# A change to a kernel

A Trainium2 kernel in Tile for eight cores. Each change is traced through the code before it is run; then its result is given, and at the end why.

## The inputs

From the reference program:

~~~python
D_MODEL = 1024
BATCH = 1
SEQ = 512
DEPTH = 2
HEAD_DIM = 64
N_TOK_HEADS = 12
TOK_W = N_TOK_HEADS * HEAD_DIM
N_MEM_HEADS = 4
MEM_W = N_MEM_HEADS * HEAD_DIM
MIX_W = TOK_W + MEM_W
N_MEM = 256
Q_BLOCK = 128
DECAY_LORA = 64
AAA_LORA = 64
GATE_LORA = 128
RWKV_SHIFT_W = 3 * TOK_W + DECAY_LORA + AAA_LORA + GATE_LORA
RWKV_IN_W = RWKV_SHIFT_W + MEM_W
FOX_IN_W = 4 * TOK_W + N_TOK_HEADS + MEM_W
N_EXPERTS = 64
TOP_K = 6
D_EXPERT = 256
D_SHARED = 256
ROUTED_SCALE = 2.5
EXPERT_BLOCK = 128
N_FOX_LAYERS = (DEPTH + 1) // 2
N_RWKV_LAYERS = DEPTH // 2
DEEPNORM_ALPHA = (2 * DEPTH) ** 0.25
DEEPNORM_BETA = (8 * DEPTH) ** -0.25
LN_EPS = 1e-5
GN_EPS = 64e-5
kernel_name = 'hybrid_fox_rwkv7_memxattn_moe_deepnorm'
~~~

The reference program's inputs, by name, type and shape, before any split over the cores:

~~~text
x: bfloat16 [1, 512, 1024]
mem: bfloat16 [1, 256, 1024]
mem_ln_g: bfloat16 [1024]
mem_ln_b: bfloat16 [1024]
w_mem_kv: bfloat16 [1024, 512]
fox_w_in: bfloat16 [1, 1024, 3340]
fox_b_f: bfloat16 [1, 12]
rwkv_w_in: bfloat16 [1, 1024, 2816]
rwkv_mu: bfloat16 [1, 2560]
rwkv_w0: bfloat16 [1, 768]
rwkv_w2: bfloat16 [1, 64, 768]
rwkv_a0: bfloat16 [1, 768]
rwkv_a2: bfloat16 [1, 64, 768]
rwkv_g2: bfloat16 [1, 128, 768]
rwkv_k_k: bfloat16 [1, 768]
rwkv_k_a: bfloat16 [1, 768]
rwkv_r_k: bfloat16 [1, 12, 64]
rwkv_lnx_g: bfloat16 [1, 768]
rwkv_lnx_b: bfloat16 [1, 768]
w_out: bfloat16 [2, 1024, 1024]
ln1_g: bfloat16 [2, 1024]
ln1_b: bfloat16 [2, 1024]
w_router: bfloat16 [2, 1024, 64]
router_bias: bfloat16 [2, 64]
w_exp_gate: bfloat16 [2, 64, 1024, 256]
w_exp_up: bfloat16 [2, 64, 1024, 256]
w_exp_down: bfloat16 [2, 64, 256, 1024]
w_sh_gate: bfloat16 [2, 1024, 256]
w_sh_up: bfloat16 [2, 1024, 256]
w_sh_down: bfloat16 [2, 256, 1024]
ln2_g: bfloat16 [2, 1024]
ln2_b: bfloat16 [2, 1024]
~~~

## The kernel

This version passes the check below. Parts that the changes do not touch are left out, as marked.

~~~python
import numpy as np
from contextlib import ExitStack
from concourse import mybir
import concourse.bass as bass
from concourse.kernels.custom_comms import mesh
F32 = mybir.dt.float32
BF = mybir.dt.bfloat16
AL = mybir.AluOpType
AF = mybir.ActivationFunctionType
AX = mybir.AxisListType
RG = [list(range(8))]
C8 = ("core_a", "core_b", "hbm")
ALPHA = float(4 ** 0.25)
SRC = [0, 2, 3, 4, 6, 7]
SLOTS = 512
W = 96
NE = 8
_DBG = None
def input_shard_spec():
    e = (None, C8, None, None)
    return {
        "w_exp_gate": e, "w_exp_up": e, "w_exp_down": e,
        "mem": (None, C8, None),
    }
class Kern:
    def __init__(self, tc, ins, outs):
        self.tc, self.nc, self.ins, self.out = tc, tc.nc, ins, outs[0]
    def dbg(self, name, ap):
        if _DBG is None:
            return
        t = self.nc.dram_tensor("dbg_" + name, list(ap.shape), ap.dtype)
        self.nc.sync.dma_start(out=t[:], in_=ap)
        _DBG.append("dbg_" + name)
    def pst(self, shape=(128, 512), dt=F32):
        return self.ps.tile(list(shape), dt, name="pst", tag="b")
    def warm(self, n):
        for _ in range(n):
            w = self.pst()
            self.nc.tensor.matmul(w[:], lhsT=self.idb[:], rhs=self.wz[:], start=True, stop=True)
    def consts(self, pe, late):
        nc, p = self.nc, self.per
        g = nc.gpsimd
        def sel(out, in_, pattern, cm, op, fill, base=0):
            g.affine_select(out, in_, pattern=pattern, compare_op=op, fill=fill, base=base, channel_multiplier=cm)
        if not late:
            zf = pe.tile([128, 128], F32, name="zf")
            g.memset(zf[:], 0.0)
            self.idf = p.tile([128, 128], F32, name="idf")
            sel(self.idf[:], zf[:], [[-1, 128]], 1, AL.not_equal, 1.0)
            self.idb = p.tile([128, 128], BF, name="idb")
            nc.vector.tensor_copy(self.idb[:], self.idf[:])
            self.neg = p.tile([128, 128], BF, name="neg")
            sel(self.neg[:], zf[:], [[-1, 128]], 1, AL.is_ge, -1e30)
            self.wz = p.tile([128, 512], BF, name="wz")
            g.memset(self.wz[:], 0.0)
            self.mh = p.tile([128, 1], F32, name="mh")
            nc.vector.memset(self.mh[:], -0.5)
            return
        onef = pe.tile([128, 128], F32, name="onef")
        g.memset(onef[:], 1.0)
        self.U1 = p.tile([128, 128], BF, name="U1")
        sel(self.U1[:], onef[:], [[1, 128]], -1, AL.is_gt, 0.0)
        self.U0 = pe.tile([128, 128], BF, name="U0")
        sel(self.U0[:], onef[:], [[1, 128]], -1, AL.is_ge, 0.0)
        self.L1 = pe.tile([128, 128], BF, name="L1")
        sel(self.L1[:], onef[:], [[-1, 128]], 1, AL.is_gt, 0.0)
        self.oneb = p.tile([128, 128], BF, name="oneb")
        nc.vector.memset(self.oneb[:], 1.0)
        self.iota = p.tile([128, 128], BF, name="iota")
        it32 = pe.tile([128, 128], F32, name="it32")
# ... lines 71 to 73 left out
        for m in (2, 4, 8, 16, 32, 64):
            t0 = pe.tile([128, 128], BF, name="bdt%d" % m)
            sel(t0[:], onef[:], [[-m, 128 // m], [0, m]], 1, AL.is_ge, 0.0)
            t = (p if m == 64 else pe).tile([128, 128], BF, name="bd%d" % m)
# ... lines 78 to 82 left out
        while n < 128:
            t = p.tile([128, 128], BF, name="ll%d" % n)
# ... lines 85 to 89 left out
        self.bob = p.tile([128, 128], BF, name="bob")
        nc.vector.tensor_scalar(self.bob[:], bd[64][:], 1.0 / 64, None, op0=AL.mult)
        self.cen = p.tile([128, 128], BF, name="cen")
        nc.vector.tensor_tensor(self.cen[:], self.idb[:], self.bob[:], op=AL.subtract)
        self.um = p.tile([128, 2, 128], BF, name="um")
        nc.vector.tensor_scalar(self.um[:, 0], self.U1[:], -1.0, None, op0=AL.mult)
        nc.vector.tensor_copy(self.um[:, 1], self.U0[:])
        self.cst = p.tile([128, 2], F32, name="cst")
        nc.vector.memset(self.cst[:, 0:1], float(15 * np.log(2.0)))
        nc.vector.memset(self.cst[:, 1:2], 64e-5)
        self.one8 = p.tile([128, 8], F32, name="one8")
        nc.vector.memset(self.one8[:], 1.0)
        self.slotid = p.tile([128, 4], F32, name="slotid")
        g.iota(self.slotid[:], [[128, 4]], base=0, channel_multiplier=1, allow_small_or_imprecise_dtypes=True)
        self.sel4 = p.tile([128, 4, 64], BF, name="sel4")
        self.selt = p.tile([128, 16], BF, name="selt")
# ... lines 106 to 112 left out
    def layer_norm(self, pool, x, gb, n, out, w=1024):
        nc = self.nc
        st = pool.tile([n, 2, 6], F32, name="lnst", tag="lnst")
        for i in range(2):
            nc.vector.bn_stats(st[:, i], x[:, i * 512:(i + 1) * 512])
        mv = pool.tile([n, 2], F32, name="lnmv", tag="lnmv")
        nc.vector.bn_aggr(mv[:], st[:].rearrange("p a b -> p (a b)"))
        rs = pool.tile([n, 2], F32, name="lnrs", tag="lnrs")
# ... lines 121 to 127 left out
    def load_gb(self, gv, bv, n, name):
        nc = self.nc
        t = self.per.tile([n, 2, 1024], BF, name=name, tag="gb", bufs=2)
        self.gated(t[:, 0], gv.partition_broadcast(n))
        self.gated(t[:, 1], bv.partition_broadcast(n))
        return t
    def build(self):
        tc, nc, ins = self.tc, self.nc, self.ins
# ... lines 136 to 142 left out
        self.xm = self.per.tile([64, 1024], F32, name="xm")
        with tc.sbuf_pool(name="m0", bufs=1) as m0:
            with tc.sbuf_pool(name="mE", bufs=1) as mE:
# ... lines 146 to 150 left out
                self.rwkv_loads()
            with tc.sbuf_pool(name="mL", bufs=1, reuse_waits="tile") as mL:
                self.fox_b(mL)
        self.dbg("xm1", self.xm[:])
# ... lines 155 to 160 left out
    def gated(self, out, in_):
        d = self.nc.sync.dma_start(out=out, in_=in_)
        if len(self.wq) >= 2:
            self.tc.add_manual_dep(d.ins, self.wq[-2].ins.name, mybir.DependencyInfo(mybir.DependencyClass.Sync, mybir.DependencyReason.DATA), reason="load depth")
        self.wq.append(d)
        return d
    def mix0_loads(self, p, pe):
        nc, ins = self.nc, self.ins
        hp = self.hp
        q, a = nc.sync, nc.scalar
        self.xnat = pe.tile([128, 4, 1024], BF, name="xnat")
        xd = ins["x"][0].rearrange("(j p) f -> p j f", p=128)
        w = ins["fox_w_in"][0]
        self.wf = p.tile([128, 8, 4, 128], BF, name="wfox")
        self.mem = pe.tile([32, 1024], BF, name="memx")
        self.memgb = pe.tile([32, 2, 1024], BF, name="memgb")
        self.wkv = pe.tile([128, 8, 512], BF, name="wkv")
        self.wfl = p.tile([128, 8, 64], BF, name="wfl")
        nc.vector.memset(self.wfl[:], 0.0)
        self.bf = p.tile([64, 1], BF, name="bfb")
        nc.vector.memset(self.bf[:], 0.0)
        self.xown = p.tile([64, 1024], BF, name="xown")
        self.wqm = self.per.tile([128, 8, 256], BF, name="wqm", tag="wqm")
        self.wo = self.per.tile([128, 8, 1024], BF, name="wo", tag="wo")
# ... lines 185 to 201 left out
    def load_experts(self, L):
        nc, ins = self.nc, self.ins
        wsh = self.per.tile([128, 8, 2, 256], BF, name="wsh", tag="wsh")
        wsd = self.per.tile([128, 2, 1024], BF, name="wsd", tag="wsd")
        wr = self.per.tile([128, 8, 64], BF, name="wr", tag="wr")
        rb = self.per.tile([64, 64], BF, name="rb", tag="rb")
# ... lines 208 to 217 left out
        for e in range(NE):
            if L == 1 and e == 5:
                self.gb2n = self.load_gb(ins["ln2_g"][1], ins["ln2_b"][1], 64, "gb21")
            wg = self.wp.tile([128, 8, 256], BF, name="wg", tag="wg")
            wu = self.wp.tile([128, 8, 256], BF, name="wu", tag="wu")
            wd = self.wp.tile([128, 2, 1024], BF, name="wd", tag="wd")
# ... lines 224 to 228 left out
    def late_loads(self):
        pass
    def hilo(self, ps, hi, lo):
        nc = self.nc
        nc.scalar.activation(hi, ps, AF.Copy)
        nc.vector.tensor_tensor(lo, ps, hi, op=AL.subtract)
    def mem_kv(self, p):
        nc, tc = self.nc, self.tc
        mf = p.tile([32, 1024], F32, name="memf", tag="memf")
        nc.vector.tensor_copy(mf[:], self.mem[:])
        self.layer_norm(p, mf[:], self.memgb, 32, mf[:])
        mT = p.tile([128, 8, 2, 32], BF, name="mT")
        kts = p.tile([128, 2, 32], F32, name="kts")
        vs = p.tile([32, 256], F32, name="vs")
        self.kTm = self.per.tile([128, 2, 256], F32, name="kTm")
        self.vm = self.per.tile([128, 2, 256], F32, name="vm")
        def one():
            pt = self.pst([128, 8, 32])
            for k in range(8):
                nc.tensor.transpose(pt[:, k], mf[:, k * 128:(k + 1) * 128], self.idf[0:32, 0:32])
            self.hilo(pt[:], mT[:, :, 0], mT[:, :, 1])
        def two():
            for m in range(2):
# ... lines 252 to 254 left out
                nc.scalar.activation(kts[:, m], pk[:, 0], AF.Copy)
                nc.vector.tensor_tensor(kts[:, m], kts[:, m], pk[:, 1], op=AL.add)
            pv = self.pst([32, 256])
            for k in range(8):
                for s in range(2):
                    nc.tensor.matmul(pv[:], lhsT=mT[:, k, s], rhs=self.wkv[:, k, 256:512], start=(k == 0 and s == 0), stop=(k == 7 and s == 1))
            nc.scalar.activation(vs[:], pv[:], AF.Copy)
            with tc.collective(replica_groups=RG, shared_outs=[self.kTm[:], self.vm[:]], sems=2) as cc:
                i0 = cc.remote_dma_broadcast_einops(self.kTm[:], kts[:], remote_sem=cc.sems[0], repeat="R p m f -> S p m (R f)")
                i1 = cc.remote_dma_broadcast_einops(self.vm[:], vs[:], remote_sem=cc.sems[1], repeat="R (p j) f -> S (R p) j f", sizes=dict(p=16, j=2))
# ... lines 265 to 267 left out
    def mem_q(self, p, xTo, hl):
        nc = self.nc
        qT = p.tile([128, 2, 64], F32, name="qTm", tag="qTm")
        for m in range(2):
            pq = self.pst([128, 64 * hl])
            for k in range(8):
                nc.tensor.matmul(pq[:], lhsT=self.wqm[:, k, m * 128:(m + 1) * 128], rhs=xTo[:, k], start=(k == 0), stop=(k == 7))
            nc.scalar.activation(qT[:, m], pq[:, 0:64], AF.Copy, scale=0.125)
            if hl == 2:
                nc.vector.scalar_tensor_tensor(qT[:, m], pq[:, 64:128], 0.125, qT[:, m], op0=AL.mult, op1=AL.add)
        return qT
    def mem_units(self, p, qT, mo):
        nc = self.nc
        def unit(h):
            b = (h % 2) * 64
            d = {}
            def A():
                s = self.pst([64, 256])
                nc.tensor.matmul(s[:], lhsT=qT[b:b + 64, h // 2], rhs=self.kTm[b:b + 64, h // 2], start=True, stop=True)
                nm = p.tile([64, 2], F32, name="mnm", tag="mnm", bufs=3)
                nc.vector.reduce_max(nm[:, 0:1], s[:], axis=AX.X, negate=True)
                pp = p.tile([64, 256], F32, name="mpp", tag="mpp", bufs=2)
                nc.scalar.activation(pp[:], s[:], AF.Exp, bias=nm[:, 0:1], accum_out=nm[:, 1:2])
                d["nm"], d["pp"] = nm, pp
            def C():
                pT = self.pst([128, 2, 64])
                ppv = d["pp"][:].rearrange("q (m j) -> q j m", j=2)
                for j in range(2):
                    nc.tensor.transpose(pT[:, j], ppv[:, j], self.idf[0:64, 0:64])
                d["pTs"] = p.tile([128, 2, 64], F32, name="mpT", tag="mpT", bufs=2)
                nc.vector.tensor_copy(d["pTs"][:], pT[:])
                nc.vector.reciprocal(d["nm"][:, 1:2], d["nm"][:, 1:2])
            def D():
                o = self.pst([64, 64])
                for j in range(2):
                    nc.tensor.matmul(o[:], lhsT=d["pTs"][:, j], rhs=self.vm[:, j, h * 64:(h + 1) * 64], start=(j == 0), stop=(j == 1))
                nc.scalar.activation(mo[:, h * 64:(h + 1) * 64], o[:], AF.Copy, scale=d["nm"][:, 1:2])
            return A, C, D
        return [unit(h) for h in range(4)]
    def mem_out(self, p, mo, nh=2):
        nc = self.nc
        pt = self.pst([128, 2, 64])
        for m in range(2):
            nc.tensor.transpose(pt[:, m], mo[:, m * 128:(m + 1) * 128], self.idf[0:64, 0:64])
        if nh == 1:
            mx = p.tile([128, 2, 64], BF, name="memx_h")
            nc.vector.tensor_copy(mx[:], pt[:])
            return mx
        mx = p.tile([128, 2, 2, 64], BF, name="memx_hl")
        self.hilo(pt[:], mx[:, :, 0], mx[:, :, 1])
        return mx[:].rearrange("p m a t -> p m (a t)")
    def skew(self, us):
        for t in range(len(us) + 2):
            for st in range(3):
                if 0 <= t - st < len(us):
                    us[t - st][st]()
    def send_mix(self, p, mixs, nh=2):
        mr = p.tile([128, 8, 64 * nh], BF, name="mixr")
        src = mixs[:].rearrange("p s a t -> p s (a t)") if nh == 2 else mixs[:]
        mesh.tile_mesh_alltoall_device(self.tc, mr[:], src, replica_groups=RG)
        return mr
    def out_proj(self, p, mr, mx, gb, nh=2, tx="xa"):
        nc = self.nc
        xa = p.tile([64, 1024], F32, name="xa", tag=tx)
        pos = [self.pst([64 * nh, 512]), self.pst([64 * nh, 512])]
        kt = [(mx[:, 0], 6), (mx[:, 1], 7)] + [(mr[:, SRC[i]], i) for i in range(6)]
        for hf in range(2):
            sl = slice(hf * 512, (hf + 1) * 512)
            for i, (l, k) in enumerate(kt):
                nc.tensor.matmul(pos[hf][:], lhsT=l, rhs=self.wo[:, k, sl], start=(i == 0), stop=(i == 7))
            nc.vector.scalar_tensor_tensor(xa[:, sl], self.xm[:, sl], ALPHA, pos[hf][0:64], op0=AL.mult, op1=AL.add)
            if nh == 2:
                nc.vector.tensor_tensor(xa[:, sl], xa[:, sl], pos[hf][64:128], op=AL.add)
        self.layer_norm(p, xa[:], gb, 64, self.xm[:])
    def fox_a(self, p, pe):
        nc = self.nc
        E = mybir.EngineType
        kv1, kv2 = self.mem_kv(pe)
        nc.scalar.preload_act_table_set("natural_log_exp_and_others")
        xT = p.tile([128, 8, 512], BF, name="xT")
        xTo = p.tile([128, 8, 64], BF, name="xTo")
        qa = [p.tile([128, 512], F32, name="qa%d" % h) for h in range(2)]
        ka = [p.tile([128, 512], F32, name="ka%d" % h) for h in range(2)]
# ... lines 351 to 354 left out
        bff = p.tile([64, 1], F32, name="bff")
        nc.vector.tensor_copy(bff[:], self.bf[:])
        nc.gpsimd.tensor_copy(self.xm[:], self.xown[:])
        with self.tc.manual_schedule(engines={E.PE}):
            kv1()
            for j in range(4):
                pt = self.pst([128, 8, 128], BF)
                for k in range(8):
                    nc.tensor.transpose(pt[:, k], self.xnat[:, j, k * 128:(k + 1) * 128], self.idb[:])
                nc.vector.tensor_copy(xT[:, 0:4, j * 128:(j + 1) * 128], pt[:, 0:4])
                nc.scalar.activation(xT[:, 4:8, j * 128:(j + 1) * 128], pt[:, 4:8], AF.Copy)
            kv2()
            pf = self.pst([64, 512])
            for k in range(8):
                nc.tensor.matmul(pf[:], lhsT=self.wfl[:, k], rhs=xT[:, k], start=(k == 0), stop=(k == 7))
            az = pe.tile([64, 512], F32, name="az")
            nc.scalar.activation(az[:], pf[:], AF.Abs, bias=bff[:])
            nc.scalar.activation(az[:], az[:], AF.Exp, scale=-1.0)
            nc.scalar.activation(az[:], az[:], AF.Ln, bias=1.0)
            mz = pe.tile([64, 512], F32, name="mz")
            nc.vector.tensor_scalar(mz[:], pf[:], bff[:], 0.0, op0=AL.add, op1=AL.min)
            nc.vector.tensor_tensor(mz[:], mz[:], az[:], op=AL.subtract)
            nc.vector.memset(az[:], 1.0)
            cc = pe.tile([64, 512], F32, name="cc", tag="memf")
            nc.vector.tensor_tensor_scan(cc[:], az[:], mz[:], 0.0, op0=AL.mult, op1=AL.add)
            for i, (dst, sc) in enumerate(((qa, 0.125), (ka, 1.0))):
                pq = self.pst()
                for k in range(8):
                    nc.tensor.matmul(pq[:], lhsT=self.wf[:, k, i], rhs=xT[:, k], start=(k == 0), stop=(k == 7))
                nc.scalar.activation(dst[0][0:64], pq[0:64], AF.Copy, scale=sc)
                nc.vector.tensor_scalar(dst[1][0:64], pq[64:128], sc, None, op0=AL.mult)
            for h in range(2):
                nc.vector.tensor_scalar(ka[h][64:65], cc[32 * h:32 * h + 1], -1.0, None, op0=AL.mult)
            vn = p.tile([128, 4, 128], F32, name="vn")
            og = p.tile([128, 4, 128], F32, name="og")
            for j in range(4):
                pv = self.pst([128, 256])
                for k in range(8):
                    nc.tensor.matmul(pv[:], lhsT=xT[:, k, j * 128:(j + 1) * 128], rhs=self.wf[:, k, 2:4].rearrange("p a f -> p (a f)"), start=(k == 0), stop=(k == 7))
                nc.vector.tensor_copy(vn[:, j], pv[:, 0:128])
                nc.scalar.activation(og[:, j], pv[:, 128:256], AF.Tanh, scale=0.5)
            nc.vector.tensor_scalar(og[:], og[:], 0.5, 0.5, op0=AL.mult, op1=AL.add)
            pt = self.pst([128, 8, 64], BF)
            for k in range(8):
# ... lines 399 to 401 left out
    def fox_b(self, p):
        nc, tc = self.nc, self.tc
        qa, ka, vn, og, xTo = self.fo
        mixs = p.tile([128, 8, 2, 64], BF, name="mixs")
        oall = p.tile([128, 4, 128], F32, name="oall")
        gb = self.gb10
        def unit(qb, h):
            n = (qb + 1) * 128
            d = {}
            def A():
                s = self.pst()
                nc.tensor.matmul(s[:, 0:n], lhsT=qa[h][:, qb * 128:qb * 128 + 128], rhs=ka[h][:, 0:n], start=True, stop=False)
                nc.tensor.matmul(s[:, n - 128:n], lhsT=self.idb[:], rhs=self.neg[:], start=False, stop=True)
                nm = p.tile([128, 2], F32, name="nm", tag="nm", bufs=4)
                nc.vector.reduce_max(nm[:, 0:1], s[:, 0:n], axis=AX.X, negate=True)
                pp = p.tile([128, 512], F32, name="pp", tag="pp", bufs=2)
                nc.scalar.activation(pp[:, 0:n], s[:, 0:n], AF.Exp, bias=nm[:, 0:1], accum_out=nm[:, 1:2])
                d["nm"], d["pp"] = nm, pp
            def C():
                pT = self.pst()
                for b in range(qb + 1):
                    nc.tensor.transpose(pT[:, b * 128:(b + 1) * 128], d["pp"][:, b * 128:(b + 1) * 128], self.idf[:])
                pTs = p.tile([128, 512], F32, name="pTs", tag="pTs", bufs=3)
                m = (n // 256) * 128
                if m:
                    nc.scalar.activation(pTs[:, 0:m], pT[:, 0:m], AF.Copy)
                nc.vector.tensor_copy(pTs[:, m:n], pT[:, m:n])
                nc.vector.reciprocal(d["nm"][:, 1:2], d["nm"][:, 1:2])
                d["pTs"] = pTs
            def D():
                o = self.pst([128, 64])
                for b in range(qb + 1):
                    nc.tensor.matmul(o[:], lhsT=d["pTs"][:, b * 128:(b + 1) * 128], rhs=vn[:, b, h * 64:(h + 1) * 64], start=(b == 0), stop=(b == qb))
                nc.vector.scalar_tensor_tensor(oall[:, qb, h * 64:(h + 1) * 64], o[:], d["nm"][:, 1:2], og[:, qb, h * 64:(h + 1) * 64], op0=AL.mult, op1=AL.mult)
            def E():
                if h:
                    pt = self.pst([128, 128])
                    nc.tensor.transpose(pt[:], oall[:, qb], self.idf[:])
                    ptv = pt[:].rearrange("p (s t) -> p s t", s=2)
                    self.hilo(ptv, mixs[:, 2 * qb:2 * qb + 2, 0], mixs[:, 2 * qb:2 * qb + 2, 1])
                    if qb == 0:
                        d["mr"] = self.send_mix(p, mixs)
            return A, C, D, E, d
        us = [unit(qb, h) for qb in (3, 2, 1, 0) for h in range(2)]
        E = mybir.EngineType
        with tc.manual_schedule(engines={E.PE, E.Activation, E.DVE}):
            qT = self.mem_q(p, xTo, 1)
            mo = p.tile([64, 256], F32, name="mo", tag="mo")
            mu = self.mem_units(p, qT, mo)
            allu = us + [u + (None, None) for u in mu]
            for t in range(len(allu) + 3):
                for st in range(4):
                    if 0 <= t - st < len(allu) and allu[t - st][st] is not None:
                        allu[t - st][st]()
            mx = self.mem_out(p, mo)
            self.out_proj(p, us[-1][4]["mr"], mx, gb)
    def split_T(self, p, tag):
        nc = self.nc
        xt = p.tile([128, 2, 8, 64], BF, name="xhl", tag=tag)
        pt = self.pst([128, 8, 64])
        for k in range(8):
            nc.tensor.transpose(pt[:, k], self.xm[:, k * 128:(k + 1) * 128], self.idf[0:64, 0:64])
        self.hilo(pt[:], xt[:, 0], xt[:, 1])
        return xt
    def moe(self, L):
        tc, nc, ins = self.tc, self.nc, self.ins
        wsh, wsd, wr, rb = self.wm
        we = self.we
        V, S, T = nc.vector, nc.scalar, nc.tensor
        E = mybir.EngineType
        gb2 = self.gb2
        with tc.sbuf_pool(name="moe%d" % L, bufs=1, reuse_waits="tile") as p:
            xs = p.tile([64, 1024], BF, name="xs")
            S.activation(xs[:], self.xm[:], AF.Copy)
            xa = p.tile([128, 4, 1024], BF, name="xall")
            ga = p.tile([128, 4, 128], BF, name="gall")
            es3 = ExitStack()
            cc = es3.enter_context(tc.collective(replica_groups=RG, shared_outs=[xa[:], ga[:]], sems=2))
            i0 = cc.remote_dma_broadcast_einops(xa[:], xs[:], remote_sem=cc.sems[0], repeat="R (p j) f -> S (R p) j f", sizes=dict(p=16, j=4))
            P = p.tile([128, 4, SLOTS + W], BF, name="P")
            YT = p.tile([128, 8, SLOTS + W], BF, name="YT")
            xt = self.split_T(p, "xhl")
            pl = self.pst([64, 64])
            for k in range(8):
                for v in range(2):
                    T.matmul(pl[:], lhsT=xt[:, v, k], rhs=wr[:, k], start=(k == 0 and v == 0), stop=(k == 7 and v == 1))
            sc = p.tile([64, 64], F32, name="sc")
            S.activation(sc[:], pl[:], AF.Tanh, scale=0.5)
            V.tensor_scalar(sc[:], sc[:], 0.5, 0.5, op0=AL.mult, op1=AL.add)
            sb = p.tile([64, 64], F32, name="sb")
            V.tensor_tensor(sb[:], sc[:], rb[:], op=AL.add)
            m8 = p.tile([64, 8], F32, name="m8")
            V.max(m8[:], sb[:])
            gs1 = p.tile([64, 2], F32, name="gs1")
# ... lines 496 to 499 left out
            gm = p.tile([64, 128], BF, name="gm")
# ... lines 501 to 505 left out
            es3.close()
            nc.gpsimd.memset(YT[:], 0.0)
            V.memset(P[:], 0.0)
            ph = self.pst([128, 4, 64])
            for m in range(4):
                for k in range(8):
                    T.matmul(ph[:, m], lhsT=wsh[:, k, m // 2, (m % 2) * 128:(m % 2) * 128 + 128], rhs=xt[:, 0, k], start=(k == 0), stop=(k == 7))
            hs0 = p.tile([128, 2, 64], F32, name="hs0")
            S.activation(hs0[:], ph[:, 0:2], AF.Silu)
            hsh = p.tile([128, 2, 64], BF, name="hsh")
            V.tensor_tensor(hsh[:], hs0[:], ph[:, 2:4], op=AL.mult)
            xb = p.tile([64, 1024], F32, name="xb")
            for hf in range(2):
                po = self.pst([64, 512])
                c = slice(hf * 512, (hf + 1) * 512)
                for m in range(2):
                    T.matmul(po[:], lhsT=hsh[:, m], rhs=wsd[:, m, c], start=(m == 0), stop=(m == 1))
                V.scalar_tensor_tensor(xb[:, c], self.xm[:, c], ALPHA, po[:], op0=AL.mult, op1=AL.add)
            pidv = V.partition_id()
            Gh = p.tile([128, 4, 8, 2], BF, name="Gh")
            for v in range(2):
                V.tensor_copy(Gh[:, :, :, v], ga[:, :, bass.ds(pidv * 8 + 64 * v, 8)])
            M = p.tile([128, 4, 8], BF, name="M")
            V.tensor_scalar(M[:], Gh[:, :, :, 0], 0.0, None, op0=AL.is_gt)
            pt = self.pst([128, 8])
            for j in range(4):
                T.matmul(pt[:], lhsT=self.oneb[:], rhs=M[:, j], start=(j == 0), stop=(j == 3))
            pr = self.pst([128, 4, 8])
            T.matmul(pr[:], lhsT=self.U1[:], rhs=M[:], start=True, stop=False)
            for j in range(3):
                T.matmul(pr[:, j + 1:4], lhsT=self.oneb[:], rhs=M[:, j:j + 1].to_broadcast([128, 3 - j, 8]), start=False, stop=(j == 2))
            sb9 = p.tile([128, 9], F32, name="sb9")
            V.memset(sb9[:, 0:1], 0.0)
            V.tensor_tensor_scan(sb9[:, 1:9], self.one8[:], pt[:], 0.0, op0=AL.mult, op1=AL.add)
            oi = p.tile([1, 8], mybir.dt.int32, name="oi")
            V.tensor_scalar(oi[:], sb9[0:1, 1:9], float(SLOTS), None, op0=AL.min)
            _, st = nc.values_load_multi_w_load_instructions(oi[0:1, 0:7], engines=[E.PE, E.DVE, E.Activation], min_val=0, max_val=SLOTS, skip_runtime_bounds_check_because="clamped to SLOTS above")
            off = [0] + list(st)
            ov = p.tile([1, 4], F32, name="ov")
            V.reduce_max(ov[:, 0:1], pt[0:1], axis=AX.X)
            V.tensor_scalar(ov[:, 1:2], sb9[0:1, 8:9], float(SLOTS), None, op0=AL.is_gt)
            fi = p.tile([1, 1], mybir.dt.int32, name="fi")
            V.scalar_tensor_tensor(fi[:], ov[:, 0:1], float(W), ov[:, 1:2], op0=AL.is_gt, op1=AL.max)
            flag = nc.values_load(fi[:], engines=[E.PE, E.DVE, E.Activation, E.Pool], min_val=0, max_val=1, skip_runtime_bounds_check_because="a comparison result")
            rk = p.tile([128, 4, 8], BF, name="rank")
            rf = p.tile([128, 4, 8], F32, name="rankf")
            V.scalar_tensor_tensor(rf[:], pr[:], -999.0, M[:], op0=AL.add, op1=AL.mult)
            V.tensor_scalar(rk[:], rf[:], 999.0, None, op0=AL.add)
            for e in range(NE):
                V.tensor_tensor(P[:, :, bass.ds(off[e], W)], self.iota[:, 0:W].unsqueeze(1).to_broadcast([128, 4, W]), rk[:, :, e:e + 1].to_broadcast([128, 4, W]), op=AL.is_equal)
            XgT = p.tile([128, 8, SLOTS + W], BF, name="XgT")
            V.memset(XgT[:, :, SLOTS:SLOTS + W], 0.0)
            PT = p.tile([128, 4, 4, 128], BF, name="PT")
            y = p.tile([128, 4, 1024], BF, name="y")
            gsl = p.tile([128, 4], F32, name="gsl")
            part = p.tile([128, 4, 1024], BF, name="part", tag="XgT")
            rc = p.tile([128, 4, 1024], BF, name="rc", tag="xall")
            with tc.manual_schedule(engines={E.PE, E.Activation, E.DVE}):
                self.warm(10)
                for k in range(8):
                    pg = self.pst()
                    for j in range(4):
                        T.matmul(pg[:], lhsT=xa[:, j, k * 128:(k + 1) * 128], rhs=P[:, j, 0:SLOTS], start=(j == 0), stop=(j == 3))
                    if k % 2:
                        V.tensor_copy(XgT[:, k, 0:SLOTS], pg[:])
                    else:
                        S.activation(XgT[:, k, 0:SLOTS], pg[:], AF.Copy)
                hts = {}
                def gate_up(e):
                    wg, wu, wd = we[e]
                    pe = self.pst([128, 4, W])
                    for m in range(4):
                        w = (wg, wu)[m // 2]
                        for k in range(8):
                            T.matmul(pe[:, m], lhsT=w[:, k, (m % 2) * 128:(m % 2) * 128 + 128], rhs=XgT[:, k, bass.ds(off[e], W)], start=(k == 0), stop=(k == 7))
                    sg = p.tile([128, 2, W], F32, name="sg", tag="sg", bufs=2)
                    S.activation(sg[:], pe[:, 0:2], AF.Silu)
                    hT = p.tile([128, 2, W], BF, name="hT", tag="hT", bufs=2)
                    V.tensor_tensor(hT[:], sg[:], pe[:, 2:4], op=AL.mult)
                    hts[e] = hT
                def down(e):
                    wd = we[e][2]
                    hT = hts[e]
                    for hf in range(2):
                        py = self.pst([128, 4, W])
                        for b in range(4):
                            for m in range(2):
                                T.matmul(py[:, b], lhsT=wd[:, m, (hf * 4 + b) * 128:(hf * 4 + b) * 128 + 128], rhs=hT[:, m], start=(m == 0), stop=(m == 1))
                        dst = YT[:, hf * 4:hf * 4 + 4, bass.ds(off[e], W)]
                        if hf:
                            V.tensor_copy(dst, py[:])
                        else:
                            S.activation(dst, py[:], AF.Copy)
                def slot_T(s):
                    pp = self.pst([128, 4, 128], BF)
                    for j in range(4):
                        T.transpose(pp[:, j], P[:, j, s * 128:(s + 1) * 128], self.idb[:])
                    V.tensor_copy(PT[:, s], pp[:])
                def slot_gates():
                    pgs = self.pst([128, 4, 8, 2])
                    for s in range(4):
                        for j in range(4):
                            T.matmul(pgs[:, s], lhsT=P[:, j, s * 128:(s + 1) * 128], rhs=Gh[:, j], start=(j == 0), stop=(j == 3))
                    ge = p.tile([128, 4, 9], F32, name="ge")
                    V.tensor_tensor(ge[:], self.slotid[:].unsqueeze(2).to_broadcast([128, 4, 9]), sb9[:].unsqueeze(1).to_broadcast([128, 4, 9]), op=AL.is_ge)
                    mk = p.tile([128, 4, 8], F32, name="mk")
                    V.tensor_tensor(mk[:], ge[:, :, 0:8], ge[:, :, 1:9], op=AL.subtract)
                    gv = p.tile([128, 4, 8, 2], F32, name="gv")
                    V.tensor_tensor(gv[:], pgs[:], mk[:].unsqueeze(3).to_broadcast([128, 4, 8, 2]), op=AL.mult)
                    V.tensor_reduce(gsl[:], gv[:].rearrange("p s e v -> p s (e v)"), axis=AX.X, op=AL.add)
                for e in range(NE):
                    gate_up(e)
                    if e:
                        down(e - 1)
                    if 1 <= e <= 4:
                        slot_T(e - 1)
                    if e == 5:
                        slot_gates()
                down(NE - 1)
                for s in range(4):
                    pp = self.pst([128, 8, 128], BF)
                    for b in range(8):
                        T.transpose(pp[:, b], YT[:, b, s * 128:(s + 1) * 128], self.idb[:])
                    if s % 2:
                        V.tensor_scalar(y[:, s], pp[:].rearrange("p b f -> p (b f)"), gsl[:, s:s + 1], None, op0=AL.mult)
                    else:
                        S.activation(y[:, s], pp[:].rearrange("p b f -> p (b f)"), AF.Copy, scale=gsl[:, s:s + 1])
                self.warm(4)
            with tc.If(flag > 0):
                self.dense(L, p, xa, Gh, XgT, y, PT)
            with tc.manual_schedule(engines={E.PE, E.Activation, E.DVE}):
                for j in range(4):
                    for hf in range(2):
                        po = self.pst()
                        for s in range(4):
                            T.matmul(po[:], lhsT=PT[:, s, j], rhs=y[:, s, hf * 512:(hf + 1) * 512], start=(s == 0), stop=(s == 3))
                        dst = part[:, j, hf * 512:(hf + 1) * 512]
                        if hf:
                            V.tensor_copy(dst, po[:])
                        else:
                            S.activation(dst, po[:], AF.Copy)
            with tc.collective(replica_groups=RG, shared_outs=[rc[:]], sems=2) as cc:
                for c in range(2):
                    inc = cc.remote_dma_broadcast_einops(rc[:, 2 * c:2 * c + 2], part[:, 2 * c:2 * c + 2], remote_sem=cc.sems[c], rearrange="R (S p) j f -> S (R p) j f", sizes=dict(p=16))
                for c in range(2):
                    cc.wait_inc(cc.sems[c], inc, acquire=[rc[:, 2 * c:2 * c + 2]])
            if L == 0:
                self.rwkv_prep()
                self.load_experts(1)
            pos = [self.pst([64, 512]), self.pst([64, 512])]
            for j in range(4):
                for hf in range(2):
                    T.matmul(pos[hf][:], lhsT=self.sel4[:, j], rhs=rc[:, j, hf * 512:(hf + 1) * 512], start=(j == 0), stop=(j == 3))
            for hf in range(2):
                c = slice(hf * 512, (hf + 1) * 512)
                V.tensor_tensor(xb[:, c], xb[:, c], pos[hf][:], op=AL.add)
            if L == 0:
                self.layer_norm(p, xb[:], gb2, 64, self.xm[:])
            else:
                self.final(p, xb, lambda o: self.layer_norm(p, xb[:], gb2, 64, o))
    def dense(self, L, p, xa, Gh, XgT, y, PT):
        nc, ins = self.nc, self.ins
        V, S, T = nc.vector, nc.scalar, nc.tensor
        q = nc.gpsimd
        xT = XgT[:, :, 0:512]
        for j in range(4):
            pt = self.pst([128, 8, 128], BF)
            for k in range(8):
                T.transpose(pt[:, k], xa[:, j, k * 128:(k + 1) * 128], self.idb[:])
            V.tensor_copy(xT[:, :, j * 128:(j + 1) * 128], pt[:])
        gt = p.tile([128, 4, 8], F32, name="gt")
        V.tensor_tensor(gt[:], Gh[:, :, :, 0], Gh[:, :, :, 1], op=AL.add)
        D = p.tile([128, 4, 512], F32, name="D", tag="YT")
        for hf in range(2):
            c = slice(hf * 512, (hf + 1) * 512)
            for e in range(NE):
                sg = p.tile([128, 2, 512], F32, name="dsg", tag="P")
                hT = p.tile([128, 2, 512], BF, name="dh", tag="xs")
                for i, nm in enumerate(("w_exp_gate", "w_exp_up")):
                    w = p.tile([128, 8, 256], BF, name="dw", tag="dw")
                    q.dma_start(out=w[:], in_=ins[nm][L, e].rearrange("(k p) f -> p k f", p=128))
                    for m in range(2):
                        ph = self.pst()
                        for k in range(8):
                            T.matmul(ph[:], lhsT=w[:, k, m * 128:m * 128 + 128], rhs=xT[:, k], start=(k == 0), stop=(k == 7))
                        if i:
                            V.tensor_tensor(hT[:, m], sg[:, m], ph[:], op=AL.mult)
                        else:
                            S.activation(sg[:, m], ph[:], AF.Silu)
                wd = p.tile([128, 2, 512], BF, name="dwd", tag="xhl")
                q.dma_start(out=wd[:], in_=ins["w_exp_down"][L, e].rearrange("(k p) f -> p k f", p=128)[:, :, c])
                for j in range(4):
                    po = self.pst()
                    for m in range(2):
                        T.matmul(po[:], lhsT=hT[:, m, j * 128:(j + 1) * 128], rhs=wd[:, m], start=(m == 0), stop=(m == 1))
                    if e == 0:
                        V.tensor_scalar(D[:, j], po[:], gt[:, j, e:e + 1], None, op0=AL.mult)
                    else:
                        V.scalar_tensor_tensor(D[:, j], po[:], gt[:, j, e:e + 1], D[:, j], op0=AL.mult, op1=AL.add)
            V.tensor_copy(y[:, :, c], D[:])
        V.memset(PT[:], 0.0)
        for j in range(4):
            V.tensor_copy(PT[:, j, j], self.idb[:])
    def rwkv_loads(self):
        nc, ins = self.nc, self.ins
        q = nc.sync
        hp = self.hp
        p = self.per
        w = ins["rwkv_w_in"][0]
        self.rw = p.tile([128, 8, 5, 128], BF, name="rww")
        for i in range(3):
            self.gated(out=self.rw[:, :, i], in_=w[:, bass.ds(hp * 128 + i * 768, 128)].rearrange("(k p) f -> p k f", p=128))
        self.gated(out=self.rw[:, :, 3:5], in_=w[:, 2304:2560].rearrange("(k p) (a f) -> p k a f", p=128, a=2))
        self.wqm1 = p.tile([128, 8, 256], BF, name="wqm1", tag="wqm")
        self.gated(out=self.wqm1[:], in_=w[:, 2560:2816].rearrange("(k p) f -> p k f", p=128))
        self.wo1 = p.tile([128, 8, 1024], BF, name="wo1", tag="wo")
        self.gated(out=self.wo1[:], in_=ins["w_out"][1].rearrange("(k p) f -> p k f", p=128))
        self.prow = p.tile([16, 128], BF, name="prow")
        nc.vector.memset(self.prow[:], 0.0)
        d = bass.ds(hp * 128, 128)
        mu = ins["rwkv_mu"]
        rows = [mu[:, bass.ds(hp * 128 + i * 768, 128)] for i in range(3)] + [mu[:, 2304:2432], mu[:, 2432:2560]]
        rows += [ins[n][:, d] for n in ("rwkv_w0", "rwkv_a0", "rwkv_k_k", "rwkv_k_a")]
        rows += [ins["rwkv_r_k"][0].rearrange("h d -> (h d)").unsqueeze(0)[:, d]]
        rows += [ins[n][:, d] for n in ("rwkv_lnx_g", "rwkv_lnx_b")]
        for i, r in enumerate(rows):
            q.dma_start(out=self.prow[i:i + 1, :], in_=r)
        self.wlo = p.tile([128, 2, 128], BF, name="wlo")
# ... lines 734 to 737 left out
    def rwkv_prep(self):
        nc, p = self.nc, self.per
        V, T = nc.vector, nc.tensor
        pp = self.pst([128, 16], BF)
        T.transpose(pp[:], self.prow[:], self.idb[0:16, 0:16])
        pr = self.pr = p.tile([128, 16], F32, name="pr")
        V.tensor_copy(pr[:], pp[:])
        om = self.om = p.tile([128, 8], F32, name="om")
        V.tensor_scalar(om[:, 0:5], pr[:, 0:5], -1.0, 1.0, op0=AL.mult, op1=AL.add)
        V.tensor_scalar(om[:, 5:7], pr[:, 5:7], 0.5, None, op0=AL.mult)
        V.tensor_scalar(om[:, 7:8], pr[:, 8:9], -1.0, 1.0, op0=AL.mult, op1=AL.add)
        self.rkb = p.tile([128, 128], BF, name="rkb")
        V.tensor_scalar(self.rkb[:], self.bo[:], pr[:, 9:10], None, op0=AL.mult)
        self.rst = p.tile([128, 512], BF, name="rst")
        V.memset(self.rst[:], 1.0)
        V.memset(self.rst[:].rearrange("p (c t) -> p c t", c=4)[:, :, 0:1], 0.0)
    def rwkv(self):
        tc, nc = self.tc, self.nc
        E = mybir.EngineType
        V, S, T, G = nc.vector, nc.scalar, nc.tensor, nc.gpsimd
# ... lines 758 to 760 left out
        with tc.sbuf_pool(name="rw", bufs=1, reuse_waits="tile") as p:
            def b5(nm, dt=BF, tag=None):
                return p.tile([128, 512], dt, name=nm, tag=tag or nm)
            xt = p.tile([128, 8, 64], BF, name="xt")
# ... lines 765 to 769 left out
            X = p.tile([128, 8, 8, 64], BF, name="X2T")
            mesh.tile_mesh_allgather_device(tc, X[:], xt[:], "R p k t -> S p R k t", replica_groups=RG)
            def zeroed(hd):
                t = p.tile([128, 4, 128], BF, name="Ps", tag="Ps%d" % hd, bufs=3)
                G.memset(t[:], 0.0)
                return t
            Ps = {(n, hd): zeroed(hd) for n in (1, 2, 4) for hd in range(2)}
            h = {}
            ar = p.tile([128, 2, 512], BF, name="ar")
            Ab = {(i, hd): p.tile([128, 4, 128], BF, name="Ab%d%d" % (i, hd)) for i in range(2) for hd in range(2)}
            Ak = {(i, hd): p.tile([128, 4, 128], BF, name="Ak%d%d" % (i, hd)) for i in range(2) for hd in range(2)}
            Tm = [p.tile([128, 4, 128], BF, name="Tm%d" % i) for i in range(2)]
            TT = [p.tile([128, 4, 128], BF, name="TT%d" % i) for i in range(2)]
# ... lines 783 to 785 left out
            rz = [p.tile([128, 4, 2, 64], BF, name="rz%d" % i) for i in range(2)]
            hs = [slice(0, 64), slice(64, 128)]
            def proj(i, nm):
                ph = self.pst()
                for k in range(8):
                    T.matmul(ph[:], lhsT=self.rw[:, k, i], rhs=X[:, :, k], start=(k == 0), stop=(k == 7))
                t = h[nm] = b5("h_" + nm, BF if nm in ("wa", "v") else F32)
                S.activation(t[:], ph[:], AF.Copy, scale=om[:, i:i + 1])
                V.scalar_tensor_tensor(t[:, 1:512], ph[:, 0:511], pr[:, i:i + 1], t[:, 1:512], op0=AL.mult, op1=AL.add)
            with tc.manual_schedule(engines={E.PE, E.Activation}):
                qT = self.mem_q(p, xt, 1)
                mo = p.tile([64, 256], F32, name="mo")
                us = self.mem_units(p, qT, mo)
                def mstep(t):
                    for st in range(3):
                        if 0 <= t - st < 4:
                            us[t - st][st]()
# ... lines 803 to 808 left out
                proj(4, "gd")
                sg = b5("sgb")
                S.activation(sg[:], h["gd"][:], AF.Tanh, scale=0.5)
                V.tensor_scalar(sg[:], sg[:], 0.5, 0.5, op0=AL.mult, op1=AL.add)
                pw, pa = self.pst(), self.pst()
                T.matmul(pw[:], lhsT=self.wlo[0:64, 0], rhs=h["wa"][0:64], start=True, stop=True)
# ... lines 815 to 819 left out
                cw = -0.5 * 0.6065306597126334
                V.tensor_scalar(lw[:], lw[:], cw, cw, op0=AL.mult, op1=AL.add)
                lc = b5("lc", F32)
                V.tensor_tensor_scan(lc[:], self.rst[:], lw[:], 0.0, op0=AL.mult, op1=AL.add)
                lcv = lc[:].rearrange(C4, c=4)
                cs = p.tile([128, 4, 4], F32, name="cs")
                V.tensor_copy(cs[:, 0], lcv[:, :, 63])
                V.tensor_copy(cs[:, 1], lcv[:, :, 127])
                V.tensor_tensor(cs[:, 2], cs[:, 1], cs[:, 0], op=AL.subtract)
                V.tensor_scalar(cs[:, 3], cs[:, 0], -1.0, None, op0=AL.mult)
                V.tensor_tensor(lcv, lcv, cs[:, 0].unsqueeze(2).to_broadcast([128, 4, 128]), op=AL.subtract)
                V.tensor_scalar(a[:], a[:], 0.5, 0.5, op0=AL.mult, op1=AL.add)
                mstep(3)
                proj(1, "k")
                kq = b5("kq")
                S.activation(kq[:], h["k"][:], AF.Square, scale=pr[:, 7:8])
                ce = p.tile([128, 4, 4], F32, name="ce")
                S.activation(ce[:], cs[:], AF.Exp)
                Ex = p.tile([128, 4, 130], F32, name="Ex")
# ... lines 839 to 846 left out
                nr = b5("nr", F32, "lw")
                V.tensor_scalar(nr[:], pn[:], 1e-24, None, op0=AL.max)
                nrb = b5("nrb", F32, "h_gd")
                S.activation(nr[:], nr[:], AF.Ln, scale=float(2 ** 30))
# ... lines 851 to 853 left out
                kk, k2 = b5("kk", F32), b5("k2", F32)
                V.tensor_scalar(kk[:], h["k"][:], pr[:, 7:8], None, op0=AL.mult)
                V.tensor_scalar(k2[:], a[:], pr[:, 8:9], om[:, 7:8], op0=AL.mult, op1=AL.add)
                V.tensor_tensor(k2[:], k2[:], h["k"][:], op=AL.mult)
                proj(2, "v")
                pg = self.pst()
                T.matmul(pg[:], lhsT=self.wlo[:, 1], rhs=sg[:], start=True, stop=True)
                g = b5("g", F32)
                S.activation(g[:], pg[:], AF.Copy)
# ... lines 863 to 866 left out
                V.tensor_tensor(ar[:, 0].rearrange(C4, c=4), kk[:].rearrange(C4, c=4), Ex[:, :, 0:128], op=AL.mult)
                def intra(src, i, dst, dve, only=None):
                    for hd in ((0, 1) if only is None else (only,)):
                        pA = self.pst([128, 4, 128])
                        for c in range(4):
                            cc = slice(c * 128, c * 128 + 128)
                            T.matmul(pA[:, c], lhsT=src[hs[hd], cc], rhs=ar[hs[hd], i, cc], start=True, stop=True)
                        m = self.um[:, i:i + 1].to_broadcast([128, 4, 128])
                        if dve:
                            V.tensor_tensor(dst[i, hd][:], pA[:], m, op=AL.mult)
                        else:
                            S.activation(dst[i, hd][:], pA[:], AF.Copy)
                            G.tensor_tensor(dst[i, hd][:], dst[i, hd][:], m, op=AL.mult)
                def tok(src, dst, sc=1.0):
                    pt = self.pst([128, 4, 128], BF)
                    for c in range(4):
                        T.transpose(pt[:, c], src[:, c * 128:(c + 1) * 128], self.idb[:])
                    return pt
# ... lines 885 to 888 left out
                late = p.tile([128, 8, 512], BF, name="late", tag="X2T")
# ... lines 890 to 895 left out
                def fill(i):
                    if i == 0:
                        intra(kt, 0, Ak, False, 0)
                        pt = tok(ar[:, 0], None)
                        for hd in range(2):
                            S.activation(rz[hd][:, :, 0], pt[:, :, hs[hd]], AF.Copy, scale=-1.0)
# ... lines 902 to 966 left out
                DG = p.tile([128, 3, 128], BF, name="DG")
                GT = p.tile([128, 3, 128], BF, name="GT")
                St, Sm = {}, {}
                def state(c, pS):
                    St[c + 1] = p.tile([128, 128], BF, name="St%d" % c)
                    Sm[c + 1] = p.tile([128, 128], BF, name="Sm%d" % c)
                    if c < 2:
                        V.tensor_tensor(St[c + 1][:], pS[:], self.bo[:], op=AL.mult)
                    V.scalar_tensor_tensor(Sm[c + 1][:], pS[:], ce[:, 0, c + 1:c + 2], self.bo[:], op0=AL.mult, op1=AL.mult)
                def hmm(c, last):
                    pS = self.pst([128, 128])
                    T.matmul(pS[:], lhsT=kN[:, c], rhs=vN[:, c], start=True, stop=False)
                    T.matmul(pS[:], lhsT=bN[:, c], rhs=Q[:, c], start=False, stop=last)
                    return pS
# ... lines 981 to 985 left out
                for c in (1, 2):
                    G.tensor_scalar(DG[:, c], self.idb[:], ce[:, 1, c:c + 1], None, op0=AL.mult)
                    V.scalar_tensor_tensor(GT[:, c], pGs[:, c - 1], ce[:, 0, c:c + 1], self.bo[:], op0=AL.mult, op1=AL.mult)
                pS1, pS2 = hmm(1, False), hmm(2, False)
# ... lines 990 to 1001 left out
                mixs = p.tile([128, 8, 64], BF, name="mixs")
# ... lines 1003 to 1031 left out
    def final(self, p, xb, mv_fn):
        tc, nc = self.tc, self.nc
        xo = p.tile([64, 8, 2, 512], BF, name="xo", tag="xall")
        xf = p.tile([64, 2, 512], BF, name="xf", tag="xs")
        ov = self.out[0].rearrange("(r p) (h f) -> p r h f", p=64, h=2)
        with tc.collective(replica_groups=RG, shared_outs=[xo[:]], sems=2) as cc:
            mv_fn(xf[:].rearrange("p h f -> p (h f)"))
            inc = [cc.remote_dma_broadcast_einops(xo[:, :, h], xf[:, h], remote_sem=cc.sems[h], repeat="R p f -> S p R f") for h in range(2)]
            for h in range(2):
                cc.wait_inc(cc.sems[h], inc[h], acquire=[xo[:, :, h]])
        for h in range(2):
            nc.sync.dma_start(out=ov[:, :, h], in_=xo[:, :, h])
def kernel(tc, ins, outs):
    with ExitStack() as es:
        k = Kern(tc, ins, outs)
        k.es = es
        k.build()
~~~

## The check

Each version is built for the chip and then run in the instruction-level simulator with its race detector on. The run must end, and the outputs must be finite and agree with the reference within bounds. A version can fail by a data race, a semaphore race, a deadlock, NaN or inf, wrong values, a read of memory that it has not written, or a refusal by the build. The simulator fills memory that was never written with NaN and refuses most reads of bytes that still belong to an earlier tile. Tile gives a tile its slot at its first write; tiles of one tag take their slots in the order in which the code first writes them, while other ready work may be reordered; a deadlock over slots is found when the kernel is built.

## Change 1, to the kernel above

~~~diff
--- before.py
+++ after.py
@@ -546,7 +546,7 @@
             V.tensor_scalar(ov[:, 1:2], sb9[0:1, 8:9], float(SLOTS), None, op0=AL.is_gt)
             fi = p.tile([1, 1], mybir.dt.int32, name="fi")
             V.scalar_tensor_tensor(fi[:], ov[:, 0:1], float(W), ov[:, 1:2], op0=AL.is_gt, op1=AL.max)
-            flag = nc.values_load(fi[:], engines=[E.PE, E.DVE, E.Activation, E.Pool], min_val=0, max_val=1, skip_runtime_bounds_check_because="a comparison result")
+            flag = nc.values_load(fi[:], engines=[E.PE, E.DVE, E.Activation, E.Pool, E.SP], min_val=0, max_val=1, skip_runtime_bounds_check_because="a comparison result")
             rk = p.tile([128, 4, 8], BF, name="rank")
             rf = p.tile([128, 4, 8], F32, name="rankf")
             V.scalar_tensor_tensor(rf[:], pr[:], -999.0, M[:], op0=AL.add, op1=AL.mult)
@@ -558,8 +558,6 @@
             PT = p.tile([128, 4, 4, 128], BF, name="PT")
             y = p.tile([128, 4, 1024], BF, name="y")
             gsl = p.tile([128, 4], F32, name="gsl")
-            part = p.tile([128, 4, 1024], BF, name="part", tag="XgT")
-            rc = p.tile([128, 4, 1024], BF, name="rc", tag="xall")
             with tc.manual_schedule(engines={E.PE, E.Activation, E.DVE}):
                 self.warm(10)
                 for k in range(8):
@@ -633,6 +631,8 @@
                 self.warm(4)
             with tc.If(flag > 0):
                 self.dense(L, p, xa, Gh, XgT, y, PT)
+            part = p.tile([128, 4, 1024], BF, name="part", tag="XgT")
+            rc = p.tile([128, 4, 1024], BF, name="rc", tag="xall")
             with tc.manual_schedule(engines={E.PE, E.Activation, E.DVE}):
                 for j in range(4):
                     for hf in range(2):
@@ -673,17 +673,20 @@
             for k in range(8):
                 T.transpose(pt[:, k], xa[:, j, k * 128:(k + 1) * 128], self.idb[:])
             V.tensor_copy(xT[:, :, j * 128:(j + 1) * 128], pt[:])
-        gt = p.tile([128, 4, 8], F32, name="gt")
-        V.tensor_tensor(gt[:], Gh[:, :, :, 0], Gh[:, :, :, 1], op=AL.add)
+        gt = p.tile([128, 8, 4], F32, name="gt")
+        V.tensor_tensor(gt[:], Gh[:, :, :, 0].rearrange("p j e -> p e j"), Gh[:, :, :, 1].rearrange("p j e -> p e j"), op=AL.add)
         D = p.tile([128, 4, 512], F32, name="D", tag="YT")
         for hf in range(2):
             c = slice(hf * 512, (hf + 1) * 512)
-            for e in range(NE):
+            V.memset(D[:], 0.0)
+            with self.tc.For_i(0, NE) as e:
                 sg = p.tile([128, 2, 512], F32, name="dsg", tag="P")
                 hT = p.tile([128, 2, 512], BF, name="dh", tag="xs")
+                ge = p.tile([128, 4], F32, name="dge")
+                V.tensor_copy(ge[:], gt[:, bass.ds(e, 1)])
                 for i, nm in enumerate(("w_exp_gate", "w_exp_up")):
                     w = p.tile([128, 8, 256], BF, name="dw", tag="dw")
-                    q.dma_start(out=w[:], in_=ins[nm][L, e].rearrange("(k p) f -> p k f", p=128))
+                    q.dma_start(out=w[:], in_=ins[nm][L][bass.ds(e, 1)].rearrange("o (k p) f -> p (o k) f", p=128))
                     for m in range(2):
                         ph = self.pst()
                         for k in range(8):
@@ -692,16 +695,13 @@
                             V.tensor_tensor(hT[:, m], sg[:, m], ph[:], op=AL.mult)
                         else:
                             S.activation(sg[:, m], ph[:], AF.Silu)
-                wd = p.tile([128, 2, 512], BF, name="dwd", tag="xhl")
-                q.dma_start(out=wd[:], in_=ins["w_exp_down"][L, e].rearrange("(k p) f -> p k f", p=128)[:, :, c])
+                wd = p.tile([128, 2, 512], BF, name="dwd")
+                q.dma_start(out=wd[:], in_=ins["w_exp_down"][L][bass.ds(e, 1)].rearrange("o (k p) f -> p (o k) f", p=128)[:, :, c])
                 for j in range(4):
                     po = self.pst()
                     for m in range(2):
-                        T.matmul(po[:], lhsT=hT[:, m, j * 128:(j + 1) * 128], rhs=wd[:, m], start=(m == 0), stop=(m == 1))
-                    if e == 0:
-                        V.tensor_scalar(D[:, j], po[:], gt[:, j, e:e + 1], None, op0=AL.mult)
-                    else:
-                        V.scalar_tensor_tensor(D[:, j], po[:], gt[:, j, e:e + 1], D[:, j], op0=AL.mult, op1=AL.add)
+                        T.matmul(po[:], lhsT=hT[:, m, j * 128:j * 128 + 128], rhs=wd[:, m], start=(m == 0), stop=(m == 1))
+                    V.scalar_tensor_tensor(D[:, j], po[:], ge[:, j:j + 1], D[:, j], op0=AL.mult, op1=AL.add)
             V.tensor_copy(y[:, :, c], D[:])
         V.memset(PT[:], 0.0)
         for j in range(4):
~~~

### Trace

1. The hunks, in order.
 - `flag` is now loaded on `E.SP` too.
 - `part` (tag `XgT`) and `rc` (tag `xall`) move from before the manual schedule to after the `tc.If`.
 - `gt` changes from [128,4,8] to [128,8,4], written through rearranged views of `Gh`.
 - `V.memset(D[:], 0.0)` is added for each `hf`.
 - The Python loop over experts becomes `self.tc.For_i(0, NE)`. A new tile `dge` [128,4] F32 gets a copy of row `e` of `gt`.
 - The two weight loads take `bass.ds(e, 1)` and a folded `o` axis. `dwd` leaves tag `xhl` for its own tag.
 - The matmul slice is respelled. The `e == 0` branch goes and the accumulate form is always used, with scalar `ge[:, j:j + 1]`.

2. Which engines enter the branch? The body uses PE (`T.matmul`), DVE, Activation (`S.activation`) and Pool (`q = nc.gpsimd`). By default the back edge of a dynamic Tile loop drains and joins all five engines. With the old list, SP would not hold the condition while the others met SP in a barrier inside a conditional. The added `E.SP` gives SP the same `fi` value, so the five agree. `fi` is written by `V.scalar_tensor_tensor(fi[:], ...)` before the load. Cores may disagree on `flag`, but the barrier lies within one core. This closes on the new engine list.

3. Can SP's wait for `fi` form a cycle? `fi` depends on `ov`, hence on `pt`, `M`, `Gh` and `ga`. `ga` arrives by a collective whose `es3.close()` is above. Expert loads on SP could at worst wait for earlier weights' readers on PE, and those wait for `off` and arithmetic, not for SP to pass the branch. `self.load_experts(1)` comes after the If. Part of `load_experts` is left out; the printed lines show no edge back from SP to `fi`.

4. Do moved `part` and `rc` change slots? A tile takes its slot at its first write. `part` is first written by `dst = part[:, j, ...]` and `rc` at the collective below it, both after the If in both versions. `XgT` is written and read in `dense` as `xT`, and `xa` is read there by the transposes; both uses precede the new tiles in code order. Could a peer that skips `dense` write `rc` over `xa` here? `rc` is in `shared_outs`, and a collective's ready signals are what peers wait for; `rc`'s slot needs `xa`'s readers done, the dense ones included. The move leaves that intact.

5. `gt` by hand. `Gh[:, :, :, 0]` is [128,4,8] with element steps 16 and 2; rearranged it is [128,8,4] with steps 2 and 16. Output [128,8,4], both inputs [128,8,4]; `gt[p,e,j] = Gh[p,j,e,0] + Gh[p,j,e,1]`. The partition axis stays first and both inputs start at partition 0. Before, `gt[:, j, e]` was the multiplier; now `ge[:, j]` is `gt[:, e, j]`, the same value. `gt` is 128 B in either layout.

6. `V.tensor_copy(ge[:], gt[:, bass.ds(e, 1)])`: output [128,4], input [128,1,4], four elements per partition each. Is the extra unit axis a refusal? The hardware operand is a start address with step and count pairs, so a unit count moves nothing. A register offset on a DVE operand already occurs in `ga[:, :, bass.ds(pidv * 8 + 64 * v, 8)]`. For e = 0, 3, 7 the offsets are 0, 12, 28 and the last element is 31 of 32. Whether the builder compares ranks is not shown; this stays a risk of the build, not a finding.

7. The weight loads. `ins["w_exp_gate"][L][bass.ds(e, 1)]` is [1,1024,256]; `"o (k p) f -> p (o k) f"` gives [128,8,256], matching `w`. `o` has size 1, so `(o k)` is one step. For down, [1,256,1024] gives [128,2,1024], cut by `c` to [128,2,512], matching `dwd`. e reaches 7 of the 8 local experts (64 over eight cores). The DMA is issued by Pool, which runs the loop and holds `e`. Dim 0 on the SBUF side is the 128 partitions, and later dims stay inside the row.

8. Accumulation. Trip e = 0: `D` holds zeros from the memset, so the first `scalar_tensor_tensor` gives `po * ge + 0`, equal to the old `tensor_scalar`. Trip 3 adds to trips 0 to 2; trip 7 completes. Then `V.tensor_copy(y[:, :, c], D[:])` reads it, and the second `hf` clears `D` again on the same engine after that read. `D` is written before the loop, so no trip reads unwritten bytes. The scalar `ge` is read after a DVE write; the Trainium skill's page on VectorE warns that the DRAIN after every DVE op does not make a same-engine read safe when a scalar operand follows its producer. Tile tracks this dependence, and matmuls and a PSUM wait sit between as well.

9. Buffers across the back edge. `dw` is written twice per trip, for gate and then up; the second write waits for the eight-step matmuls of both `m`. At e = 0 to 1, the next load of `dw` follows the drain and all-engine barrier, so the reads of trip 0 are done. The same barrier covers `dsg`, `dh`, `dge` and `dwd`. `dsg` is 4096 B in the `P` slot of 4·608·2 = 4864 B, and P's last reads are in `slot_T` and `slot_gates` and the gather, before the If. `dh` is 2048 B in `xs`, also 64-partition 2048 B. `D` is 8192 B in `YT`'s 9728 B.

10. PSUM: per trip four `ph` and four `po`, each [128,512] F32, one 2 KiB bank. Every one is drained within its trip: `ph` by Silu or the multiply, `po` by the accumulate. Each group starts with `start=(k == 0)` or `start=(m == 0)`, so no bits carry over a trip.

11. Space: `dwd` adds 2·512·2 = 2048 B per partition and `dge` 16 B before padding. The full total cannot be formed because the pool lines are left out. `For_i(0, NE)` omits the step; the printed text does not say whether it has a default.

12. Weighing. No race, no cycle and no wrong index follows from the printed lines. The riskiest new access is the reload of single-slot `dw` by Pool in trip e+1 against PE's reads in trip e, closed by the loop's drain and barrier with all five engines inside the branch. What remains are build questions: the unit axis in the copy to `ge`, the default step, and 2 KiB of space. The forecast is a pass, with a build refusal as the likeliest alternative.

Verdict before the run: it passes the check (chance of passing: 64 in 100).

### Result

The version passed the check.

## Why change 1 passed

A near version deadlocked:

~~~text
concourse.bass_interp.DeadlockException: Deadlock detected!
Tile D1_1733 (needed by I-1735, InstMemset from kernel.py::680) is waiting for a slot of tag 'xall' of pool 'moe0' (bufs=1); all of that tag's slots are held by xall_897.
If the tiles on a line above must be live at the same time, raise bufs= for their tag or give some of them another tag.
Core 0, ins I-1736, BassTileLoopBlock from kernel.py::681 deadlocked waiting for instruction I-1735, InstMemset from kernel.py::680 to complete in instruction I-1736
Core 0, ins I-1832, InstTensorCopy from kernel.py::707 deadlocked waiting for instruction I-1801, InstTensorScalarPtr from kernel.py::705 to complete in instruction I-1832
[cut]
~~~

From that version to this one (the hunks that bear on the fault; one other is left out):

~~~diff
--- before.py
+++ after.py
@@ -676,34 +676,32 @@
         gt = p.tile([128, 8, 4], F32, name="gt")
         V.tensor_tensor(gt[:], Gh[:, :, :, 0].rearrange("p j e -> p e j"), Gh[:, :, :, 1].rearrange("p j e -> p e j"), op=AL.add)
-        D = [p.tile([128, 4, 512], F32, name="D%d" % i, tag=t) for i, t in enumerate(("YT", "xall"))]
-        for d in D:
-            V.memset(d[:], 0.0)
-        with self.tc.For_i(0, NE) as e:
-            sg = p.tile([128, 2, 512], F32, name="dsg", tag="P")
-            hT = p.tile([128, 2, 512], BF, name="dh", tag="xs")
-            ge = p.tile([128, 4], F32, name="dge")
-            V.tensor_copy(ge[:], gt[:, bass.ds(e, 1)])
-            for i, nm in enumerate(("w_exp_gate", "w_exp_up")):
-                w = p.tile([128, 8, 256], BF, name="dw", tag="dw")
-                q.dma_start(out=w[:], in_=ins[nm][L][bass.ds(e, 1)].rearrange("o (k p) f -> p (o k) f", p=128))
-                for m in range(2):
-                    ph = self.pst()
-                    for k in range(8):
-                        T.matmul(ph[:], lhsT=w[:, k, m * 128:m * 128 + 128], rhs=xT[:, k], start=(k == 0), stop=(k == 7))
-                    if i:
-                        V.tensor_tensor(hT[:, m], sg[:, m], ph[:], op=AL.mult)
-                    else:
-                        S.activation(sg[:, m], ph[:], AF.Silu)
-            for hf in range(2):
-                c = slice(hf * 512, (hf + 1) * 512)
-                wd = p.tile([128, 2, 512], BF, name="dwd", tag="xhl")
+        D = p.tile([128, 4, 512], F32, name="D", tag="YT")
+        for hf in range(2):
+            c = slice(hf * 512, (hf + 1) * 512)
+            V.memset(D[:], 0.0)
+            with self.tc.For_i(0, NE) as e:
+                sg = p.tile([128, 2, 512], F32, name="dsg", tag="P")
+                hT = p.tile([128, 2, 512], BF, name="dh", tag="xs")
+                ge = p.tile([128, 4], F32, name="dge")
+                V.tensor_copy(ge[:], gt[:, bass.ds(e, 1)])
+                for i, nm in enumerate(("w_exp_gate", "w_exp_up")):
+                    w = p.tile([128, 8, 256], BF, name="dw", tag="dw")
+                    q.dma_start(out=w[:], in_=ins[nm][L][bass.ds(e, 1)].rearrange("o (k p) f -> p (o k) f", p=128))
+                    for m in range(2):
+                        ph = self.pst()
+                        for k in range(8):
+                            T.matmul(ph[:], lhsT=w[:, k, m * 128:m * 128 + 128], rhs=xT[:, k], start=(k == 0), stop=(k == 7))
+                        if i:
+                            V.tensor_tensor(hT[:, m], sg[:, m], ph[:], op=AL.mult)
+                        else:
+                            S.activation(sg[:, m], ph[:], AF.Silu)
+                wd = p.tile([128, 2, 512], BF, name="dwd")
                 q.dma_start(out=wd[:], in_=ins["w_exp_down"][L][bass.ds(e, 1)].rearrange("o (k p) f -> p (o k) f", p=128)[:, :, c])
                 for j in range(4):
                     po = self.pst()
                     for m in range(2):
-                        T.matmul(po[:], lhsT=hT[:, m, j * 128:(j + 1) * 128], rhs=wd[:, m], start=(m == 0), stop=(m == 1))
-                    V.scalar_tensor_tensor(D[hf][:, j], po[:], ge[:, j:j + 1], D[hf][:, j], op0=AL.mult, op1=AL.add)
-        for hf in range(2):
-            V.tensor_copy(y[:, :, hf * 512:(hf + 1) * 512], D[hf][:])
+                        T.matmul(po[:], lhsT=hT[:, m, j * 128:j * 128 + 128], rhs=wd[:, m], start=(m == 0), stop=(m == 1))
+                    V.scalar_tensor_tensor(D[:, j], po[:], ge[:, j:j + 1], D[:, j], op0=AL.mult, op1=AL.add)
+            V.tensor_copy(y[:, :, c], D[:])
         V.memset(PT[:], 0.0)
         for j in range(4):
~~~

It holds because the dense arm takes its reused slots from tiles whose last printed access comes before `with tc.If(flag > 0):`. `D` keeps `tag="YT"`, and `YT` is last read by the `T.transpose(pp[:, b], YT[:, b, ...` loop ahead of the branch. `P`, in whose slot `dsg` lands, is also last read ahead of the branch.

The near version put `D1` on `xall`. Its message says D1_1733, needed by memset I-1735, waits for the one slot of that tag, held by xall_897, and the loop I-1736 waits for that memset. The holder is `xa`, which the arm itself reads in `T.transpose(pt[:, k], xa[:, j, ...`. Those reads precede the memset, yet the slot was not given up. Likely a tile made outside the block and read inside it keeps its slot until the block ends. That fits an If being scheduled as one unit, but the message does not give the reason.

This version has one `D`, cleared and copied to `y[:, :, c]` once per half, so it needs no second 8192-byte slot. `rc`, also on `xall`, is first written after the If.

The added `E.SP` gives SP the flag too. The near run stopped on the slot, so it does not show whether that edit was needed.

On a chip. No chip run of this version is shown, and a pass in the simulator leaves that open.

The trace in hindsight. The trace reached the pass without naming the near version's danger. Step 4 notes that `xa` is read in `dense` and that `rc` is written after the If. Step 9 says when `P` is last read and gives `D` 8192 B in `YT`'s 9728 B, which recounts (4·512·4 and 8·608·2), but not that `YT`'s last read precedes the branch.

Steps 6 and 11 left the unit axis, the omitted `For_i` step and the space open; the build took all three. Step 2's barrier argument for SP is not isolated by either run. Steps 5, 7 and 8 reason about values in an arm that no printed result shows to have been taken, so the pass does not confirm them.

To carry over. When a tile inside a `tc.If` arm borrows a `bufs=1` tag from a tile made outside, check that the holder's last access comes before the arm, not inside it.
